# A change to a kernel

A Trainium2 kernel in raw Bass. Each change is traced through the code before it is run; then its result is given, and at the end why.

## The inputs

From the reference program:

~~~python
D_MODEL = 1024
BATCH = 1
SEQ = 128
DEPTH = 1
DEC_BATCH = 1
DEC_SEQ = 512
PAST_LEN = 128
GRID_W = 64
D_MIX = D_MODEL
GLA_HEADS = 4
GLA_WIDTH = D_MIX // 2
GLA_DV = GLA_WIDTH // GLA_HEADS
GLA_DK = GLA_DV // 2
GLA_LOWRANK = 16
GLA_GATE_NORM = 16.0
GLA_CHUNK = 64
SGU_WIDTH = D_MIX - GLA_WIDTH
SGU_GROUPS = 4
SGU_CH = SGU_WIDTH // SGU_GROUPS
SGU_CHUNK = 128
N_EXPERTS = 16
EC_CAPACITY_FACTOR = 2
D_EXPERT = 2048
EPS = 1e-6
QK_W = GLA_HEADS * GLA_DK
OFF_Q = 0
OFF_K = OFF_Q + QK_W
OFF_V = OFF_K + QK_W
OFF_G = OFF_V + GLA_WIDTH
OFF_AF = OFF_G + GLA_WIDTH
OFF_AB = OFF_AF + GLA_LOWRANK
OFF_U = OFF_AB + GLA_LOWRANK
OFF_SV = OFF_U + SGU_WIDTH
D_IN = OFF_SV + SGU_WIDTH
kernel_name = "hybrid_gla_sgu_ecmoe_diffusion_step"
_drawn_inputs = setup_inputs
def setup_inputs(seed: int = 0) -> dict:
    key = jax.random.key(seed)
    ks = jax.random.split(key, 32)
    f32 = jnp.float32
    nrm = lambda i, shape, s: jax.random.normal(ks[i], shape, f32) * s
    st_shape = (DEC_BATCH, DEPTH, GLA_HEADS, GLA_DK, GLA_DV)
    return {
        "x_prompt": nrm(0, (BATCH, SEQ, D_MODEL), 1.0),
        "x_sample": nrm(1, (DEC_BATCH, DEC_SEQ, D_MODEL), 1.0),
        "state_gla_fwd": nrm(2, st_shape, 0.5),
        "state_gla_bwd": nrm(3, st_shape, 0.5),
        "c": nrm(4, (DEC_BATCH, D_MODEL), 1.0),
        "c_ctx": nrm(5, (D_MODEL,), 1.0),
        "ada_w": nrm(6, (DEPTH, D_MODEL, 6 * D_MODEL), 0.5 * D_MODEL ** -0.5),
        "ada_b": nrm(7, (DEPTH, 6 * D_MODEL), 0.02),
        "norm1_w": 1.0 + nrm(8, (DEPTH, D_MODEL), 0.02),
        "w_in": nrm(9, (DEPTH, D_MODEL, D_IN), D_MODEL ** -0.5),
        "gla_wa2_f": nrm(10, (DEPTH, GLA_LOWRANK, QK_W), GLA_LOWRANK ** -0.5),
        "gla_ba_f": nrm(11, (DEPTH, QK_W), 0.1),
        "gla_wa2_b": nrm(12, (DEPTH, GLA_LOWRANK, QK_W), GLA_LOWRANK ** -0.5),
        "gla_ba_b": nrm(13, (DEPTH, QK_W), 0.1),
        "gla_norm_w": 1.0 + nrm(14, (DEPTH, GLA_DV), 0.02),
        "sgu_norm_w": 1.0 + nrm(15, (DEPTH, SGU_WIDTH), 0.02),
        "sgu_ws": nrm(16, (DEPTH, SGU_GROUPS, SGU_CHUNK, SGU_CHUNK), SGU_CHUNK ** -0.5),
        "sgu_bs": 1.0 + nrm(17, (DEPTH, SGU_GROUPS, SGU_CHUNK), 0.02),
        "w_out": nrm(18, (DEPTH, D_MIX, D_MODEL), D_MIX ** -0.5),
        "norm2_w": 1.0 + nrm(19, (DEPTH, D_MODEL), 0.02),
        "router_w": nrm(20, (DEPTH, D_MODEL, N_EXPERTS), D_MODEL ** -0.5),
        "exp_w1": nrm(21, (DEPTH, N_EXPERTS, D_MODEL, D_EXPERT), D_MODEL ** -0.5),
        "exp_w3": nrm(22, (DEPTH, N_EXPERTS, D_MODEL, D_EXPERT), D_MODEL ** -0.5),
        "exp_w2": nrm(23, (DEPTH, N_EXPERTS, D_EXPERT, D_MODEL), D_EXPERT ** -0.5),
        "final_norm_w": 1.0 + nrm(24, (D_MODEL,), 0.02),
    }
def setup_inputs(seed=0):
    import zlib
    import numpy as np
    out = dict(_drawn_inputs(seed))
    spreads = {}
    factors = {'state_gla_fwd': 8.0,
     'state_gla_bwd': 8.0,
     'gla_norm_w': 8.0,
     'sgu_norm_w': 8.0,
     'sgu_bs': 8.0,
     'norm2_w': 8.0,
     'final_norm_w': 2.873}
    for name, (base, spread) in spreads.items():
        noise = np.random.default_rng([zlib.crc32(name.encode()), seed]).standard_normal(out[name].shape)
        drawn = base * np.exp(spread * noise) if base else spread * noise
        out[name] = __import__('jax').numpy.asarray(drawn.astype(out[name].dtype))
    for name, factor in factors.items():
        out[name] = (out[name] * factor).astype(out[name].dtype)
    return out
~~~

## The kernel

This version passes the check below. Parts that the changes do not touch are left out, as marked.

~~~python
from contextlib import ExitStack
import numpy as np
import concourse.bass as bass
from concourse import mybir
ALU = mybir.AluOpType
ACT = mybir.ActivationFunctionType
F32 = mybir.dt.float32
I32 = mybir.dt.int32
U32 = mybir.dt.uint32
AX_X = mybir.AxisListType.X
P = 128
D = 1024
KT = D // P
SAMPLE, PROMPT = 512, 128
TILES = (SAMPLE + PROMPT) // P
ST = SAMPLE // P
TOK = SAMPLE + PROMPT
HEADS, DK, DV = 4, 64, 128
CH = 64
CHUNKS = TOK // CH
SCH = SAMPLE // CH
# ... lines 22 to 26 left out
CAP_S, CAP_P = 2 * SAMPLE // EXPERTS, 2 * PROMPT // EXPERTS
# ... lines 28 to 35 left out
CHUNK_F = 4096
RING = 6
TRUNK_RING = 3
# ... lines 39 to 44 left out
def shape_constants():
    j = np.arange(P)[:, None]
    i = np.arange(P)[None, :]
    same = (j // CH) == (i // CH)
# ... lines 49 to 51 left out
    keep = np.broadcast_to((np.arange(TOK) % CH != 0).astype(np.float32), (P, TOK))
# ... lines 53 to 62 left out
FRONT = {("cvec",): 1, ("posC",): 4, ("posR", 0): 5, ("posR", 1): 6, ("posR", 2): 7, ("posR", 3): 0, ("vec",): 1, ("adaF", 0): 1, ("adaG", 0): 6,
         ("xT", 0): 2, ("adaF", 1): 7, ("xT", 1): 3, ("adaG", 1): 6, ("xT", 2): 4, ("xT", 3): 5, ("qkS", 0): 1, ("qkS", 1): 2, ("qkS", 2): 0,
# ... lines 65 to 71 stand in the diff
    names = list(FRONT)
    names += [("qkP",), ("wsT",)]
# ... lines 74 to 79 left out
    names += [("sv", 0), ("sum", 9), ("sv", 1), ("mix", 0), ("o", 0)] + [(name, t - i) for t in range(2, TILES) for i, name in enumerate(("sv", "mix"))]
    names += [("bias_two",), ("mT", 0)]
# ... lines 82 to 102 stand in the diff
        bank = FRONT.get(name, PLACED.get(name))
        if bank is None:
# ... lines 105 to 108 left out
JOB, TRUNK_IN_BANK = job_numbers()
# ... lines 110 to 115 left out
PART = 32
PADDED = 3 * PART
PARTS = 3
EXPERT_CHUNKS = [(which, k2) for k2 in range(KT // 2) for which in range(2)]
ADA = [("ada", 512 * c) for c in range(12)]
EXTRA = ("first", "second")
TRUNK_CHUNKS = [(ADA[0], 0), (ADA[1], 1), (("in", COL_QK), 2), (ADA[2], "first"), (ADA[3], "second"), (ADA[4], 0), (("in", COL_V), 1),
# ... lines 123 to 129 left out
    before = [i for i in range(n) if CHUNK_SLOT[i] == slot]
# ... lines 131 to 134 left out
def trunk_kernel(nc, x_prompt, x_sample, s0_f, s0_b, c, c_ctx, ada_w, ada_b, norm1_w, w_in, wa2_f, ba_f,
                 wa2_b, ba_b, gla_norm_w, sgu_norm_w, sgu_ws, sgu_bs, w_out, norm2_w, router_w, w1, w3, w2,
                 final_norm_w, table, pos_row, pos_col, y_prompt, y_sample, new_f, new_b):
    with ExitStack() as ctx:
        def sb(name, cols):
            return ctx.enter_context(nc.sbuf_tensor(name, [P, cols], F32))
        def sem(name):
            return ctx.enter_context(nc.semaphore(name))
# ... lines 143 to 164 left out
        hT = feat[:].rearrange("p (k n) -> p k n", k=KT)
# ... lines 166 to 171 left out
        up = TRUNK_RING * CHUNK_F
# ... lines 173 to 176 left out
        att = ring[:, up + 10240:up + 11264].rearrange("p (b h n) -> p b h n", b=2, h=HEADS)
# ... lines 178 to 188 left out
        gate1_rows = both[:, 5120:7168].rearrange("p (w d) -> p w d", w=2)
# ... lines 190 to 198 left out
        out_tmp = both[:, 9216:10240].rearrange("p (b n) -> p b n", b=2)
# ... lines 200 to 232 left out
        slot_quarter = both[:, 7794:7842].bitcast(U32).rearrange("p (r e) -> p r e", r=PARTS)
# ... lines 234 to 275 left out
        h_turned = [sem(f"h_turned{part}") for part in range(PARTS)]
# ... lines 277 to 280 left out
        mod_first_ready = sem("mod_first_ready")
        gate1_zeroed = sem("gate1_zeroed")
# ... lines 283 to 289 stand in the diff
        ones_ready = sem("ones_ready")
        last_loaded = sem("last_loaded")
# ... lines 292 to 360 left out
        s_ready = sem("s_ready")
# ... lines 362 to 364 left out
        x1_ready = sem("x1_ready")
# ... lines 366 to 381 left out
        def bank(n):
            return psum[:, n % BANKS, :]
        def wait_filled(eng, n):
            eng.wait_ge(psum_filled[n % BANKS], n // BANKS + 1)
        def wait_stored(eng, n):
            eng.wait_ge(psum_stored[n % BANKS], n // BANKS + 1)
        def wait_bank_free(pe, n):
            if n >= BANKS:
                wait_stored(pe, n - BANKS)
        def filled(ins, n):
            ins.then_inc(psum_filled[n % BANKS], 1)
        def stored(ins, n):
            ins.then_inc(psum_stored[n % BANKS], 1)
# ... lines 395 to 457 left out
        def _(sp):
# ... lines 459 to 464 left out
            for c, (piece, loaded) in enumerate(first_pieces):
                if c == 0:
                    for kt, owns in enumerate(((ada_first_loaded, ada_first_loaded), (ada_second_loaded, loaded))):
                        for half, own in enumerate(owns):
                            sp.dma_start(piece.rearrange("p (k s n) -> p k s n", k=KT, s=2)[:, :, half, P * kt:P * (kt + 1)],
                                         ada_k[:, :, D * half + P * kt:D * half + P * (kt + 1)]).then_inc(own, 16)
                for half, own in enumerate((ada_shift_loaded[c], loaded) if c > 0 else ()):
                    sp.dma_start(piece.rearrange("p (k s n) -> p k s n", k=KT, s=2)[:, :, half, :],
                                 ada_k[:, :, D * half + 256 * c:D * half + 256 * (c + 1)]).then_inc(own, 16)
# ... lines 474 to 477 left out
            def load_expert_chunk(m, expert):
                slot = EXPERT_SLOT[m % RING]
                if m < 8:
                    which, k2 = EXPERT_CHUNKS[m]
# ... lines 482 to 487 left out
            for n, ((name, col), slot) in enumerate(TRUNK_CHUNKS):
# ... lines 489 to 503 left out
                if n == 14:
                    sp.wait_ge(fin_ready, 1)
                    sp.dma_start(new_f[0, 0].rearrange("h d e -> d h e"), fin[0:DK, :, :]).then_inc(state_saved, 16)
                    sp.dma_start(new_b[0, 0].rearrange("h d e -> d h e"), fin[DK:P, :, :]).then_inc(state_saved, 16)
# ... lines 508 to 538 left out
        def _(pool):
# ... lines 540 to 544 left out
            for gr in range(4):
                lo = gr * PART
                pool.dma_start(a_up[lo:lo + LOWRANK, :, 0:DK], wa2_f[0].rearrange("r (h n) -> r h n", n=DK)).then_inc(wa_loaded, 16)
                pool.dma_start(a_up[lo + LOWRANK:lo + 2 * LOWRANK, :, DK:P], wa2_b[0].rearrange("r (h n) -> r h n", n=DK))\
# ... lines 549 to 553 left out
            pool.dma_start(sgu_b, sgu_bs.rearrange("a g n -> a (g n)").to_broadcast([P, 512])).then_inc(sguw_loaded, 16)
# ... lines 555 to 559 left out
            nc.gpsimd.memset(att, 0.0).then_inc(pool_zeroed, 1)
# ... lines 561 to 563 left out
            def double_diagonal(t):
                wait_stored(pool, JOB["attF", t])
                wait_stored(pool, JOB["attB", t])
                nc.gpsimd.tensor_tensor(att[:, t % 2, :, :], att[:, t % 2, :, :], twice_diag[:, None, :].to_broadcast([P, HEADS, P]), ALU.mult)\
                    .then_inc(att_ready, 1)
            def save_rows(t):
                pool.wait_ge(x1_ready, t + 1)
# ... lines 571 to 573 left out
            def gather(expert):
                for part in range(PARTS):
# ... lines 576 to 590 left out
            wait_filled(pool, JOB["mT", 0])
            clear_gate2(1)
            double_diagonal(2)
            for t in range(ST):
                save_rows(t)
                if t + 3 < TILES:
# ... lines 597 to 616 stand in the diff
            pool.wait_ge(slots_ready, 2)
            pool.indirect_dma_start(out=xe_rows_p, out_offset=None, in_=xn2_dram,
                                    in_offset=bass.IndirectOffsetOnAxis(ap=slot_first_p[0:CAP_P, 0:1], axis=0)).then_inc(gathered_p, 16)
            gather(1)
            for half in range(2):
                pool.dma_start(final_half[half * CAP_S:(half + 1) * CAP_S, :],
                               final_norm_w[512 * half:512 * (half + 1)].rearrange("(a n) -> a n", a=1).to_broadcast([CAP_S, 512]))\
# ... lines 624 to 652 left out
        def _(pe):
            def ada_product(c5, steps=range(2)):
# ... lines 655 to 659 left out
                for i in steps:
# ... lines 661 to 799 left out
            for name, lo, hi in (("aS", 0, SAMPLE), ("aP", SAMPLE, TOK)):
                n = JOB[name,]
                wait_bank_free(pe, n)
                for i in range(2):
                    for gr in range(4):
                        kt = 4 * i + gr
                        mm = nc.tensor.matmul(bank(n)[gr * PART:(gr + 1) * PART, 0:hi - lo], w_a[:, kt, :], hT[:, kt, lo:hi],
# ... lines 807 to 810 left out
            for hd in range(HEADS):
                n = JOB["zS", hd]
                wait_bank_free(pe, n)
                filled(nc.tensor.matmul(bank(n), a_up[:, hd, :], aT[:, 0:SAMPLE], start=True, stop=True), n)
            n = JOB["zP",]
            wait_bank_free(pe, n)
            for hd in range(HEADS):
                mm = nc.tensor.matmul(bank(n)[:, hd * P:(hd + 1) * P], a_up[:, hd, :], aT[:, SAMPLE:TOK], start=True, stop=True)
# ... lines 819 to 825 left out
            for t in range(TILES):
# ... lines 827 to 830 left out
                for hd in range(HEADS):
                    mm = nc.tensor.transpose(bank(n)[:, hd * P:(hd + 1) * P], kdT[:, hd, t * P:(t + 1) * P], ident)
                filled(mm, n)
            for t in range(TILES):
# ... lines 835 to 839 left out
                for hd in range(HEADS):
                    for half, n in enumerate(jobs):
                        rows = slice(half * CH, (half + 1) * CH)
                        mm = nc.tensor.matmul(bank(n)[:, hd * P:(hd + 1) * P], kd[rows, t, hd, :],
                                              v[rows, t, hd * P:(hd + 1) * P], start=True, stop=True)
                        if hd == HEADS - 1:
                            filled(mm, n)
            def gate2_products():
                pe.wait_ge(gate2_step, 4 * KT)
                n = JOB["g2",]
                wait_bank_free(pe, n)
                for half in range(2):
                    for w in range(2):
                        at = PART * (2 * half + w)
                        mm = nc.tensor.matmul(bank(n)[at:at + PART, :], ones.to_broadcast([P, PART]), gate2_sums(half, w), start=True, stop=True)
                filled(mm, n)
            def attention(t):
                jobs = (JOB["attF", t], JOB["attB", t])
                for n in jobs:
# ... lines 859 to 866 stand in the diff
                n = JOB["o", t]
                wait_bank_free(pe, n)
                pe.wait_ge(att_ready, t + 1)
                for hd in range(HEADS):
                    o = bank(n)[:, hd * P:(hd + 1) * P]
                    vh = v[:, t, hd * P:(hd + 1) * P]
                    nc.tensor.matmul(o, att[:, t % 2, hd, :], vh, start=(hd == 0), stop=False, skip_group_check=True)
                for hd in range(HEADS):
                    o = bank(n)[:, hd * P:(hd + 1) * P]
                    for half in range(2):
                        ck = 2 * t + half
                        mm = nc.tensor.matmul(o[half * CH:(half + 1) * CH, :], q[:, hd, ck * CH:(ck + 1) * CH],
                                              states[:, ck, hd, :], start=False, stop=True, skip_group_check=True)
                filled(mm, n)
# ... lines 881 to 888 left out
            def gate1_products():
# ... lines 890 to 892 left out
                for w in range(2):
                    for half in range(2):
                        at = PART * (2 * w + half)
                        mm = nc.tensor.matmul(bank(n)[at:at + PART, :], ones.to_broadcast([P, PART]), gate1_sums[:, w, half * 512:(half + 1) * 512],
                                              start=True, stop=True)
                filled(mm, n)
            def gate_channels(gr):
# ... lines 900 to 902 left out
                for kt in range(KT):
                    mm = nc.tensor.matmul(bank(n), w[:, kt, gr * P:(gr + 1) * P], hT[:, kt, 0:SAMPLE], start=(kt == 0), stop=(kt == KT - 1))
                filled(mm, n)
            def gate_channels_prompt():
# ... lines 907 to 909 left out
                for gr in range(GROUPS):
                    for kt in range(KT):
                        mm = nc.tensor.matmul(bank(n)[:, gr * P:(gr + 1) * P], w[:, kt, gr * P:(gr + 1) * P], hT[:, kt, SAMPLE:TOK],
# ... lines 913 to 930 left out
            gla_out(0)
# ... lines 932 to 934 left out
            def spare_products(name, at, count):
                wait_bank_free(pe, JOB[(name,) + at])
                for i in range(count):
                    nc.tensor.matmul(bank(JOB[(name,) + at])[:, 0:3 * P], ident, consts[:, 0:3 * P], start=True, stop=True)
            def mix_turn(t):
                pe.wait_ge(o_ready, t + 1)
                n = JOB["mT", t]
                wait_bank_free(pe, n)
# ... lines 943 to 960 stand in the diff
                pe.wait_ge(x1_ready, t + 1)
                for half in range(2):
                    n = JOB["hT", t, half]
                    wait_bank_free(pe, n)
                    for j in range(4):
                        kt = 4 * half + j
                        mm = nc.tensor.transpose(bank(n)[:, j * P:(j + 1) * P], by_row(x[:, t, :])[:, kt, :], ident)
                    filled(mm, n)
            def route_parts(t):
                n = JOB["lgT", t]
                wait_bank_free(pe, n)
                wait_stored(pe, JOB["hT", t, 0])
                wait_stored(pe, JOB["hT", t, 1])
# ... lines 974 to 979 left out
            def route_sum(t):
                w = 0 if t < ST else 1
                n = JOB["logit", t]
                wait_bank_free(pe, n)
                wait_stored(pe, JOB["lgT", t])
# ... lines 985 to 991 left out
            def route_bias():
# ... lines 993 to 995 left out
                for w in range(2):
                    mm = nc.tensor.matmul(bank(n)[:, w * EXPERTS:(w + 1) * EXPERTS], ident[0:2, w:w + 1].to_broadcast([2, P]), bias_two,
# ... lines 998 to 1001 left out
            route_bias_sums()
            mix_turn(0)
# ... lines 1004 to 1019 stand in the diff
                if t == 3:
                    pe.wait_ge(router_amp_ready, 1)
# ... lines 1022 to 1034 stand in the diff
            for t in range(2):
                three = probs[:, t:t + 3, :].rearrange("p t e -> p (t e)")
                mm = nc.tensor.transpose(bank(n)[0:PART + EXPERTS, t * P:(t + 1) * P], three, ident)
            filled(mm, n)
            def sample_slots():
                pe.wait_ge(top_rows_ready, 1)
# ... lines 1041 to 1049 stand in the diff
                wait_bank_free(pe, n)
                for j in range(4):
                    kt = 4 * half + j
# ... lines 1053 to 1059 stand in the diff
                pe.wait_ge(probs_ready, 2)
                n = JOB["pP",]
                wait_bank_free(pe, n)
                filled(nc.tensor.transpose(bank(n)[0:EXPERTS, 0:P], probs[:, ST, 0:EXPERTS], ident), n)
            def all_slots():
# ... lines 1065 to 1070 left out
            def prompt_rows():
# ... lines 1072 to 1078 left out
            def expert_products(expert, first=False, last=False):
                def up(which, part, kt, w):
                    role = f"{('R1', 'R3')[which]}_{part}"
                    if kt == 0:
                        wait_role_free(pe, role, expert)
                    for f4 in range(4):
                        mm = nc.tensor.matmul(role_bank(role)[f4 * PART:(f4 + 1) * PART, :], xe[:, kt, part * PART:(part + 1) * PART],
                                              w[:, kt % 2, f4 * 512:(f4 + 1) * 512], start=(kt == 0), stop=(kt == KT - 1))
                    if kt == KT - 1:
                        role_filled(mm, role)
                    return mm
                def up_chunk(which, k2):
                    return wait_expert_chunk(pe, EXPERT_CHUNKS.index((which, k2)), expert).rearrange("p (k n) -> p k n", k=2)
# ... lines 1092 to 1110 left out
                    return wait_expert_chunk(pe, 8 + i, expert).rearrange("p (k n) -> p k n", k=4)
                if not first:
# ... lines 1113 to 1136 stand in the diff
                for part, which in [(part, which) for which in range(2) for part in range(PARTS - 1)] + [(PARTS - 1, 0), (PARTS - 1, 1)]:
                    if part == 0:
                        w_last[which] = up_chunk(which, KT // 2 - 1)
                    for kt in (KT - 2, KT - 1):
                        up(which, part, kt, w_last[which])
                wait_role_free(pe, "Y_A", expert)
                wait_role_free(pe, "Y_B", expert)
                for part in range(PARTS - 1):
                    pe.wait_ge(h_turned[part], expert + 1)
                if last:
                    down_sample(0, down_chunk(0))
                    pe.wait_ge(h_turned[PARTS - 1], expert + 1)
# ... lines 1149 to 1155 left out
                for i in range(4):
# ... lines 1157 to 1159 left out
                    if i == 0:
                        pe.wait_ge(h_turned[PARTS - 1], expert + 1)
# ... lines 1162 to 1166 left out
            expert_products(0, first=True)
# ... lines 1168 to 1175 left out
        def _(act):
            steps = [0]
            def link(ins):
                steps[0] += 1
                ins.then_inc(act_step, 1)
                act.wait_ge(act_step, steps[0])
# ... lines 1182 to 1184 left out
            act.dma_start(vec_rows[V_BA:V_BA + HEADS, DK:P], ba_b.rearrange("a (h n) -> (a h) n", n=DK)).then_inc(vecs_loaded, 16)
            act.wait_ge(silu_c_zeroed, 1)
            nc.scalar.activation(stats[:, 159:160], silu_c[:, 0, 4:5], ACT.Silu)
            def store_ada_rows(first, end):
# ... lines 1189 to 1241 left out
            for m in range(5):
                n = JOB["qkS", m] if m < 4 else JOB["qkP",]
                wait_filled(act, n)
                for mm in ([m] if m < 4 else range(4)):
                    dst, scale = (q, DK ** -0.5) if mm < 2 else (k, 1.0)
                    for hh in range(2):
                        for half in range(2):
                            src = bank(n)[hh * DK:(hh + 1) * DK, :] if m < 4 else bank(n)[hh * DK:(hh + 1) * DK, mm * P:(mm + 1) * P]
                            hd = 2 * (mm % 2) + hh
# ... lines 1251 to 1278 left out
            for t in range(TILES):
                n = JOB["kd", t]
                wait_filled(act, n)
                stored(nc.scalar.copy(kd[:, t, :, :], bank(n).rearrange("p (h n) -> p h n", h=HEADS)), n)
            act.wait_ge(qe_ready, 1)
            act.wait_ge(ke_ready, 1)
            for ck in range(CHUNKS):
# ... lines 1286 to 1288 left out
                if ck < SCH:
                    moves = [(slice(0, DK), ck + 1)] * (ck + 1 < SCH) + [(slice(DK, P), ck - 1)] * (ck > 0)
                    dsts = [(rows, states[rows, to, :, :]) for rows, to in moves]
                elif ck == SCH:
                    dsts = [(slice(0, DK), states[0:DK, SCH + 1, :, :]), (slice(DK, P), fin[DK:P, :, :])]
                else:
                    dsts = [(slice(0, DK), fin[0:DK, :, :]), (slice(DK, P), states[DK:P, SCH, :, :])]
                for rows, dst in dsts:
                    ins = nc.scalar.copy(dst, src[rows])
                stored(ins, n)
            wait_filled(act, JOB["g1",])
            for gr in range(GROUPS):
# ... lines 1301 to 1304 left out
                if gr == 0:
                    n = JOB["g1",]
                    wait_filled(act, n)
                    for w in range(2):
                        for half in range(2):
                            at = PART * (2 * w + half)
                            for to in range(0, P, PART):
                                ins = nc.scalar.copy(gate1_rows[to:to + PART, w, half * 512:(half + 1) * 512], bank(n)[at:at + PART])
# ... lines 1313 to 1316 left out
            def mix_store(t):
                n = JOB["mT", t]
                wait_filled(act, n)
                if t >= 2:
                    wait_filled(act, JOB["out", t - 2, 1])
                stored(nc.scalar.activation(mixT[:, t % 2, :, :], bank(n).rearrange("p (k n) -> p k n", k=4), ACT.Identity,
                                            bias=0.0, scale=vecs[:, V_GLAW:V_GLAW + 1]), n)
# ... lines 1324 to 1332 stand in the diff
                n = JOB["o", t]
                wait_filled(act, n)
                if t >= 3:
                    wait_filled(act, JOB["mT", t - 2])
                stored(nc.scalar.copy(o_rows(t), bank(n)), n)
                act.wait_ge(o_recip, t + 1)
                nc.scalar.activation(stats[:, 108:112], stats[:, 104:108], ACT.Sqrt).then_inc(o_rs, 1)
            def h2_store(t):
                n = JOB["hT", t, 0]
                wait_filled(act, n)
                if t > 0:
                    wait_filled(act, JOB["lgT", t - 1])
                stored(nc.scalar.copy(h2T[:, 0:4, :], bank(n).rearrange("p (k n) -> p k n", k=4)), n)
# ... lines 1346 to 1351 left out
                if t == 1:
                    o_store(0)
# ... lines 1354 to 1372 stand in the diff
            wait_filled(act, JOB["out", ST - 1, 1])
            act.wait_ge(state_saved, 32)
            for half in range(2):
                own = slice(2 * half * PART, (2 * half + 1) * PART)
                for to in (2 * half, 2 * half + 1):
                    nc.scalar.copy(gate2_s[PART * to:PART * (to + 1)], bank(n)[own])
                own = slice((2 * half + 1) * PART, (2 * half + 2) * PART)
# ... lines 1380 to 1391 stand in the diff
            nc.scalar.activation(logits[:, ST:TILES], logits[:, ST:TILES], ACT.Exp).then_inc(exp_ready, 1)
            act.wait_ge(router_amp_ready, 1)
            n = JOB["XS", 1]
# ... lines 1395 to 1400 left out
            def expert_work(expert):
# ... lines 1402 to 1407 left out
                for part in range(PARTS):
# ... lines 1409 to 1427 left out
        def _(dve):
            steps = [0]
            def link(ins):
                steps[0] += 1
                ins.then_inc(vec_step, 1)
                dve.wait_ge(vec_step, steps[0])
            def mean_recip(out, sums, width, then, own=link):
                own(nc.vector.tensor_scalar(out, sums, 1.0 / width, EPS, ALU.mult, ALU.add))
# ... lines 1436 to 1458 left out
            def sum_ada(c5):
# ... lines 1460 to 1462 left out
                rows = chunk(slot).rearrange("p (k n) -> p k n", k=KT)
# ... lines 1464 to 1469 left out
                first = 2 * KT * (c5 - 4)
# ... lines 1471 to 1481 left out
            def store_sum(c5):
                base, i = (SHIFT2, 1) if c5 < 8 else (SCALE2, 2)
                own, other = (slice(64 * half, 64 * half + 64) for half in (c5 % 2, 1 - c5 % 2))
# ... lines 1485 to 1490 left out
                nc.vector.tensor_copy(mod[own, base:base + KT, 1], sum_turned[other, :, 0]).then_inc(sum_moved, 1)
# ... lines 1492 to 1570 left out
            cum4 = cum.rearrange("p (m n) -> p m n", n=CH)
            z4 = z.rearrange("p (m n) -> p m n", n=CH)
            rem4 = rem.rearrange("p (m n) -> p m n", n=CH)
            total = stats[:, 40:80]
            link(nc.vector.tensor_copy(total, cum4[:, :, CH - 1]))
            tot_b = stats[:, 40:80, None].to_broadcast([P, HEADS * CHUNKS, CH])
            link(nc.vector.tensor_tensor(cum4[DK:P], tot_b[DK:P], cum4[DK:P], ALU.subtract))
            nc.vector.tensor_tensor(cum4[DK:P], cum4[DK:P], z4[DK:P], ALU.add).then_inc(cum_ready, 1)
# ... lines 1579 to 1581 left out
            k2 = k.rearrange("p h n -> p (h n)")
# ... lines 1583 to 1587 left out
            nc.vector.tensor_tensor(rem, k2, rem, ALU.mult).then_inc(kdT_ready, 1)
            dve.wait_ge(exp_neg, 1)
            dve.wait_ge(kdT_ready, 1)
            nc.vector.tensor_tensor(k2, k2, cum, ALU.mult).then_inc(ke_ready, 1)
# ... lines 1592 to 1599 left out
            link(nc.vector.memset(states[0:DK, SCH, :, :], 0.0))
            link(nc.vector.memset(states[DK:P, SCH + 1, :, :], 0.0))
# ... lines 1602 to 1605 left out
            def advance(rows, dst, src, ck):
                for hd in range(HEADS):
                    ins = nc.vector.scalar_tensor_tensor(dst[rows, hd, :], src[rows, hd, :], chunk_decay[rows, hd, ck:ck + 1],
                                                         dst[rows, hd, :], ALU.mult, ALU.add)
                return ins
            lower, upper = slice(0, DK), slice(DK, P)
# ... lines 1612 to 1616 left out
            def mask(t):
                for name, m in (("attF", mask_f), ("attB", mask_b)):
                    n = JOB[name, t]
                    wait_filled(dve, n)
                    if name == "attB":
# ... lines 1622 to 1629 stand in the diff
                link(nc.vector.tensor_tensor(squares, ot, ot, ALU.mult))
                link(nc.vector.tensor_reduce(stats[:, 104:108], squares.rearrange("p (g n) -> p g n", g=HEADS), AX_X, ALU.add))
# ... lines 1632 to 1634 left out
                link(nc.vector.tensor_tensor(o3, o3, stats[:, 108:112, None].to_broadcast([P, HEADS, P]), ALU.mult))
# ... lines 1636 to 1640 left out
            def mix_store(t):
                n = JOB["mix", t]
                wait_filled(dve, n)
                for gr in range(GROUPS):
                    cols = slice(gr * P, (gr + 1) * P)
                    ins = nc.vector.scalar_tensor_tensor(sgu_sq[:, cols], bank(n)[:, cols], vecs[:, V_SGUW + gr:V_SGUW + gr + 1],
                                                         sgu_b[:, cols], ALU.mult, ALU.add)
                stored(ins, n)
                wait_stored(dve, n)
                nc.vector.tensor_tensor(s[:, t, :], s[:, t, :], sgu_sq, ALU.mult).then_inc(s_ready, 1)
                dve.wait_ge(s_ready, t + 1)
            def second_amps():
                link(nc.vector.scalar_tensor_tensor(amp2, mod[:, SCALE2:SCALE2 + KT, :], 1.0,
                                                    vecs2[:, 0, :, None].to_broadcast([P, KT, 2]), ALU.add, ALU.mult))
                dve.wait_ge(router_loaded, 16)
                for w in range(2):
                    ins = nc.vector.tensor_tensor(router_amp[:, :, w, :], router, amp2[:, :, w:w + 1].to_broadcast([P, KT, EXPERTS]), ALU.mult)
                ins.then_inc(router_amp_ready, 1)
            dve.wait_ge(sguw_loaded, 16)
            for t in range(TILES):
# ... lines 1661 to 1667 left out
                nc.vector.tensor_tensor(sv3, sv3, stats[:, 84:88, None].to_broadcast([P, GROUPS, P]), ALU.mult)\
                    .then_inc(sgu_vn_ready, 1)
                if t >= 1:
                    mix_store(t - 1)
                if t == 1:
# ... lines 1673 to 1677 left out
                    nc.vector.tensor_tensor(fold.rearrange("p (a n) -> p a n", a=2), ident[:, None, 0:CAP_S].to_broadcast([P, 2, CAP_S]),
                                            ident[:, None, CAP_S:P].to_broadcast([P, 2, CAP_S]), ALU.add).then_inc(fold_ready, 1)
            def residual(t, half):
                w = 0 if t < ST else 1
                n = JOB["out", t, half]
                cols = slice(half * 512, (half + 1) * 512)
                wait_filled(dve, n)
                stored(nc.vector.tensor_tensor(out_tmp[:, half, :], bank(n), gate1_rows[:, w, cols], ALU.mult), n)
                wait_stored(dve, n)
                ins = nc.vector.tensor_tensor(x[:, t, cols], x[:, t, cols], out_tmp[:, half, :], ALU.add)
                if half == 0:
                    return
                ins.then_inc(x1_ready, 1)
# ... lines 1691 to 1693 left out
            def store_route(t):
                n = JOB["hT", t, 1]
                wait_filled(dve, n)
                if t > 0:
                    wait_filled(dve, JOB["lgT", t - 1])
                stored(nc.vector.tensor_copy(h2T[:, 4:8, :], bank(n).rearrange("p (k n) -> p k n", k=4)), n)
            def store_logit_parts(t):
                n = JOB["lgT", t]
                wait_filled(dve, n)
                if t > 0:
                    wait_filled(dve, JOB["logit", t - 1])
# ... lines 1705 to 1711 left out
            def sum_gate2(half, first, end):
# ... lines 1713 to 1717 left out
                rows = chunk(slot).rearrange("p (k n) -> p k n", k=KT)
# ... lines 1719 to 1758 left out
            def softmax(lo, hi):
# ... lines 1760 to 1763 left out
                nc.vector.tensor_tensor(part, part, top[:, :, None].to_broadcast([P, n, EXPERTS]), ALU.subtract).then_inc(max_ready, 1)
# ... lines 1765 to 1768 left out
                nc.vector.tensor_tensor(probs[:, lo:hi, 0:EXPERTS], part, total[:, :, None].to_broadcast([P, n, EXPERTS]), ALU.mult)\
                    .then_inc(probs_ready, 1)
            def top_round(work, r, name=None, last=False):
                eight = slice(8 * r, 8 * r + 8)
                rows = slice(0, work.shape[0])
                values = work if name is None else bank(JOB[name,])[rows, 0:work.shape[1]]
                if name is not None:
                    wait_filled(dve, JOB[name,])
                link(nc.vector.max(top_val[rows, eight], values))
                ins = nc.vector.max_index(top_at[rows, eight], top_val[rows, eight], values)
# ... lines 1779 to 1781 left out
                ins = nc.vector.match_replace(out=work, in_to_replace=top_val[rows, eight], in_values=values, imm_value=-1.0)
# ... lines 1783 to 1794 left out
            wait_stored(dve, JOB["logit", ST - 1])
            softmax(0, ST)
            for r in range(rounds_s):
                top_round(work_s, r, "pS" if r == 0 else None, last=(r == rounds_s - 1))
# ... lines 1799 to 1803 left out
            nc.vector.copy_predicated(top_rows[:, 0, 0:CAP_S], half_mask.bitcast(I32), first_at).then_inc(top_rows_ready, 1)
            n = JOB["slotsS",]
            wait_filled(dve, n)
            stored(nc.vector.tensor_copy(slot_first_s, bank(n)[:, 0:EXPERTS]), n)
# ... lines 1808 to 1813 stand in the diff
                first, end = parts[0][0].start, parts[-1][0].stop
                src = src[:, 0:4 * (end - first)].rearrange("p (k n) -> p k n", k=4)
                for slots, w in parts:
                    shape = [P, 4, slots.stop - slots.start]
                    ins = nc.vector.tensor_tensor(xe[:, kt, slots], src[:, :, slots.start - first:slots.stop - first],
                                                  amp2[:, kt, w:w + 1].to_broadcast(shape), ALU.mult)
                own(ins)
                for slots, w in parts:
                    shape = [P, 4, slots.stop - slots.start]
                    ins = nc.vector.tensor_tensor(xe[:, kt, slots], xe[:, kt, slots],
                                                  mod[:, SHIFT2 + 4 * half:SHIFT2 + 4 * half + 4, w:w + 1].to_broadcast(shape), ALU.add)
                return ins
            def sample_rows():
                n = JOB["XS", 0]
# ... lines 1828 to 1834 left out
            wait_stored(dve, JOB["logit", ST])
# ... lines 1836 to 1844 left out
            for part in range(PARTS - 1):
                nc.vector.scalar_tensor_tensor(top_rows[:, 5 + part, :].rearrange("p (a n) -> p a n", a=4),
                                               top_rows[:, 0, None, part * PART:(part + 1) * PART].to_broadcast(shape), 4.0, quarter_at.to_broadcast(shape),
                                               ALU.mult, ALU.add)
            shape = [EXPERTS, 2, CAP_S]
            nc.vector.scalar_tensor_tensor(top_rows[:, 8, :].rearrange("p (a n) -> p a n", a=2), top_rows[:, 0, None, 0:CAP_S].to_broadcast(shape),
                                           2.0, quarter_at[:, 0:2, 0:1].to_broadcast(shape), ALU.mult, ALU.add)
            shape = [EXPERTS, 4, CAP_P]
            for twice in range(2):
                at = slice(twice * CAP_P, (twice + 1) * CAP_P)
                nc.vector.scalar_tensor_tensor(top_rows[:, 7, :].rearrange("p (a n) -> p a n", a=4)[:, :, at],
                                               top_rows[:, 0, None, CAP_S:SLOTS].to_broadcast(shape), 4.0, quarter_at.to_broadcast(shape),
# ... lines 1857 to 1864 left out
            nc.vector.tensor_copy(slot_quarter, bank(n)[:, 5 * EXPERTS:8 * EXPERTS].rearrange("p (r e) -> p r e", r=PARTS))
# ... lines 1866 to 1910 left out
            def expert_work(expert, last=False):
# ... lines 1912 to 1948 left out
                for odd in range(2):
                    rows = slice(2 * PART * odd, 2 * PART * (odd + 1))
# ... lines 1951 to 1953 left out
                for half in range(2):
                    rows, cols = slice(PART * half, PART * (half + 1)), slice(512 * half, 512 * (half + 1))
# ... lines 1956 to 1963 left out
                for half in range(2):
                    rows, cols = slice(CAP_S * half, CAP_S * (half + 1)), slice(512 * half, 512 * (half + 1))
# ... lines 1966 to 1994 left out
~~~

## The check

Each version is built for the chip and then run in the instruction-level simulator with its race detector on. The run must end, and the outputs must be finite and agree with the reference within bounds. A version can fail by a data race, a semaphore race, a deadlock, NaN or inf, wrong values, a read of memory that it has not written, or a refusal by the build. The simulator fills memory that was never written with NaN and refuses most reads of bytes that still belong to an earlier tile.

## Change 1, to the kernel above

~~~diff
--- before.py
+++ after.py
@@ -65,7 +65,7 @@
          ("qkS", 3): 3, ("adaR", 1): 6, ("adaT", 1): 7, ("xT", 4): 4, ("xT", 5): 5, ("adaR", 2): 6, ("adaT", 2): 7, ("xTp", 0): 6,
          ("xTp", 1): 7, ("xT", 6): 4, ("xT", 7): 5, ("adaR", 3): 6, ("adaT", 3): 7}
 SUMMED = range(4, 10)
-PLACED = {("hT", ST - 1, 0): 1, ("hT", ST - 1, 1): 2, ("logit", ST - 2): 7, ("lgT", ST - 1): 4, ("logit", ST - 1): 5, ("mT", ST): 7, ("pS",): 2, ("out", ST, 0): 0, ("out", ST, 1): 1,
+PLACED = {("hT", ST - 1, 0): 1, ("hT", ST - 1, 1): 2, ("logit", ST - 2): 7, ("lgT", ST - 1): 4, ("logit", ST - 1): 5, ("pS",): 2, ("out", ST, 0): 0, ("out", ST, 1): 1,
           ("slotsS",): 7, ("g2",): 6, ("hT", ST, 0): 5, ("hT", ST, 1): 4, ("lgT", ST): 7, ("XS", 0): 2, ("XS", 1): 6, ("logit", ST): 5,
           ("pP",): 5, ("slots",): 5, ("XP",): 6}
 def job_numbers():
@@ -82,21 +82,21 @@
     for t in range(2, TILES + 1):
         if t < TILES:
             names += [("attF", t), ("attB", t)]
+        names += [("o", t - 1)]
         if t == 2:
             names += [("mix", ST)]
-        names += [("o", t - 1)] + ([("logit", t - 4)] if t >= 4 else []) + [("out", t - 2, 0)]
+        names += ([("logit", t - 4)] if t >= 4 else []) + [("out", t - 2, 0)]
         if t == 2:
             names += [("bias",)]
-        if t < TILES:
-            names += [("mT", t - 1)]
+        names += [("mT", t - 1)]
         if t >= 3:
             names += [("hT", t - 3, 0), ("hT", t - 3, 1)]
         names += [("out", t - 2, 1)]
         if t >= 3:
             names += [("lgT", t - 3)]
-    names += [("hT", ST - 1, 0), ("hT", ST - 1, 1), ("g2",), ("logit", ST - 2), ("lgT", ST - 1), ("logit", ST - 1)]
-    names += [("mT", ST), ("pS",), ("out", ST, 0), ("slotsS",), ("out", ST, 1)]
-    names += [("XS", 0), ("XS", 1), ("hT", ST, 0), ("hT", ST, 1), ("lgT", ST), ("logit", ST)]
+    names += [("g2",), ("hT", ST - 1, 0), ("hT", ST - 1, 1), ("logit", ST - 2), ("lgT", ST - 1), ("logit", ST - 1)]
+    names += [("out", ST, 0), ("pS",), ("slotsS",), ("out", ST, 1)]
+    names += [("hT", ST, 0), ("hT", ST, 1), ("XS", 0), ("XS", 1), ("lgT", ST), ("logit", ST)]
     names += [("pP",), ("slots",), ("XP",)]
     numbers, in_bank, turn = {}, [0] * BANKS, 4
     for name in names:
@@ -283,7 +283,6 @@
         gate2_bias_loaded = [sem(f"gate2_bias_loaded{half}") for half in range(2)]
         gate2_zeroed = sem("gate2_zeroed")
         gate2_step = sem("gate2_step")
-        residual_step = sem("residual_step")
         gate1_bias_loaded = sem("gate1_bias_loaded")
         ada_step = sem("ada_step")
         sum_moved = sem("sum_moved")
@@ -597,20 +596,10 @@
                     double_diagonal(t + 3)
             wait_filled(pool, JOB["o", ST])
             nc.gpsimd.memset(xe[:, :, SLOTS:PADDED], 0.0).then_inc(xe_zeroed, 1)
-            cols = [slice(half * 512, (half + 1) * 512) for half in range(2)]
-            def prompt_gate(half):
-                wait_stored(pool, JOB["out", ST, half])
-                nc.gpsimd.tensor_tensor(out_tmp[:, half, :], out_tmp[:, half, :], gate1_rows[:, 1, cols[half]], ALU.mult).then_inc(residual_step, 1)
-            prompt_gate(0)
-            pool.wait_ge(residual_step, 1)
-            nc.gpsimd.tensor_tensor(x[:, ST, cols[0]], x[:, ST, cols[0]], out_tmp[:, 0, :], ALU.add).then_inc(residual_step, 1)
             pool.wait_ge(xn2_saved, 16 * ST)
             wait_stored(pool, JOB["slotsS",])
             pool.indirect_dma_start(out=xe_rows[0:CAP_S, :], out_offset=None, in_=xn2_dram[0:SAMPLE, :],
                                     in_offset=bass.IndirectOffsetOnAxis(ap=slot_first_s[0:CAP_S, 0:1], axis=0)).then_inc(gathered, 16)
-            prompt_gate(1)
-            pool.wait_ge(residual_step, 3)
-            nc.gpsimd.tensor_tensor(x[:, ST, cols[1]], x[:, ST, cols[1]], out_tmp[:, 1, :], ALU.add).then_inc(x1_ready, 1)
             save_rows(ST)
             pool.dma_start(final_w, final_norm_w.rearrange("(a n) -> a n", a=1).to_broadcast([P, D])).then_inc(final_loaded, 16)
             pool.wait_ge(xn2_saved, 16 * TILES)
@@ -859,8 +848,11 @@
                     wait_bank_free(pe, n)
                 for hd in range(HEADS):
                     for d, n in enumerate(jobs):
-                        mm = nc.tensor.matmul(bank(n)[:, hd * P:(hd + 1) * P], k[d * DK:(d + 1) * DK, hd, t * P:(t + 1) * P],
-                                              q[d * DK:(d + 1) * DK, hd, t * P:(t + 1) * P], start=True, stop=True)
+                        rows = slice(d * DK, (d + 1) * DK)
+                        for half in range(2):
+                            own = slice((2 * t + half) * CH, (2 * t + half + 1) * CH)
+                            mm = nc.tensor.matmul(bank(n)[half * CH:(half + 1) * CH, hd * CH:(hd + 1) * CH], k[rows, hd, own], q[rows, hd, own],
+                                                  start=True, stop=True)
                         if hd == HEADS - 1:
                             filled(mm, n)
             def gla_out(t):
@@ -943,18 +935,20 @@
                 for j in range(HEADS):
                     mm = nc.tensor.transpose(bank(n)[:, j * P:(j + 1) * P], o_rows(t)[:, j * P:(j + 1) * P], ident)
                 filled(mm, n)
-            def mix_out(t, half, behind=None):
-                wait_stored(pe, JOB["mT", t])
-                pe.wait_ge(s_ready, t + 1)
+            def mix_out(t, half, behind=None, steps=range(KT)):
                 w = wait_trunk_chunk(pe, CHUNK_OF["out", 512 * half])
                 n = JOB["out", t, half]
-                wait_bank_free(pe, n)
-                for kt in range(KT):
+                if steps[0] == 0:
+                    wait_stored(pe, JOB["mT", t])
+                    pe.wait_ge(s_ready, t + 1)
+                    wait_bank_free(pe, n)
+                for kt in steps:
                     mix = mixT[:, t % 2, kt, :] if kt < HEADS else s[:, t, (kt - HEADS) * P:(kt - HEADS + 1) * P]
                     mm = nc.tensor.matmul(bank(n), mix, w[:, kt, :], start=(kt == 0), stop=(kt == KT - 1))
                     if behind is not None and kt == behind[0]:
                         behind[1]()
-                filled(mm, n)
+                if steps[-1] == KT - 1:
+                    filled(mm, n)
             def by_row(rows):
                 return rows.rearrange("p (m k) -> p k m", k=KT)
             def route_turn(t):
@@ -1004,16 +998,15 @@
             for t in range(2, TILES + 1):
                 if t < TILES:
                     attention(t)
+                gla_out(t - 1)
                 if t == 2:
                     mix_channels(ST)
-                gla_out(t - 1)
                 if t >= 4:
                     route_sum(t - 4)
                 mix_out(t - 2, 0)
                 if t == 2:
                     route_bias()
-                if t < TILES:
-                    mix_turn(t - 1)
+                mix_turn(t - 1)
                 if t >= 3:
                     route_turn(t - 3)
                 mix_out(t - 2, 1)
@@ -1022,13 +1015,14 @@
                     pe.wait_ge(group_sum_ready, 1)
                 if t >= 3:
                     route_parts(t - 3)
+            gate2_products()
             route_turn(ST - 1)
             route_sum(ST - 2)
-            gate2_products()
+            mix_out(ST, 0, steps=range(0, 1))
             route_parts(ST - 1)
+            mix_out(ST, 0, steps=range(1, 2))
             route_sum(ST - 1)
-            mix_turn(ST)
-            spare_products("hT", (ST, 0), 1)
+            mix_out(ST, 0, steps=range(2, 5))
             pe.wait_ge(probs_ready, 1)
             n = JOB["pS",]
             wait_bank_free(pe, n)
@@ -1041,9 +1035,12 @@
                 n = JOB["slotsS",]
                 wait_bank_free(pe, n)
                 filled(nc.tensor.transpose(bank(n)[:, 0:EXPERTS], top_rows[:, 0, :], ident[0:EXPERTS, 0:EXPERTS]), n)
-            mix_out(ST, 0)
-            mix_out(ST, 1, (4, sample_slots))
-            spare_products("lgT", (ST,), 3)
+            mix_out(ST, 0, steps=range(5, KT))
+            mix_out(ST, 1)
+            spare_products("lgT", (ST,), 2)
+            sample_slots()
+            spare_products("lgT", (ST,), 4)
+            route_turn(ST)
             pe.wait_ge(gathered, 16)
             for half in range(2):
                 n = JOB["XS", half]
@@ -1053,7 +1050,6 @@
                     mm = nc.tensor.transpose(bank(n)[:, j * CAP_S:(j + 1) * CAP_S], by_row(xe_rows[0:CAP_S, :])[:, kt, :],
                                              ident[0:CAP_S, 0:CAP_S])
                 filled(mm, n)
-            route_turn(ST)
             pe.wait_ge(xe_zeroed, 1)
             wait_stored(pe, JOB["XS", 0])
             def prompt_probs():
@@ -1113,24 +1109,23 @@
                     pe.wait_ge(xe_ready, expert)
                 if first:
                     behind = {(0, 0, 0): [lambda: route_parts(ST)], (0, 0, 1): [lambda: route_sum(ST)], (0, 1, 0): [prompt_probs],
-                              (1, 0, 1): [all_slots], (1, 1, 1): [prompt_rows]}
-                    for k2 in range(2):
+                              (1, 0, 1): [all_slots], (2, 0, 0): [prompt_rows]}
+                    ahead = EXPERT_CHUNKS[:5]
+                    for which, k2 in ahead:
                         if k2 == 2:
                             wait_stored(pe, JOB["XS", 1])
-                        for which in range(2):
-                            w = up_chunk(which, k2)
-                            for kt in (2 * k2, 2 * k2 + 1):
-                                for r in (0, 1):
-                                    up(which, r, kt, w)
-                                for work in behind.get((k2, which, kt % 2), ()):
-                                    work()
+                        w = up_chunk(which, k2)
+                        for kt in (2 * k2, 2 * k2 + 1):
+                            for r in (0, 1):
+                                up(which, r, kt, w)
+                            for work in behind.get((k2, which, kt % 2), ()):
+                                work()
                     wait_stored(pe, JOB["XP",])
-                    wait_stored(pe, JOB["XS", 1])
                 for k2 in range(KT // 2 - 1):
                     for which in range(2):
                         w = up_chunk(which, k2)
                         for kt in (2 * k2, 2 * k2 + 1):
-                            for r in ((2,) if first and k2 < 2 else range(PARTS)):
+                            for r in ((2,) if first and (which, k2) in ahead else range(PARTS)):
                                 mm = up(which, r, kt, w)
                         mm.then_inc(w13_read, 1)
                 w_last = [None, None]
@@ -1324,9 +1319,10 @@
             def square(t):
                 act.wait_ge(x1_ready, t + 1)
                 nc.scalar.activation(xn2[:, t, :], x[:, t, :], ACT.Square, accum_out=stats[:, 96:97]).then_inc(x1_squared, 1)
-            def scale_rows(t):
+            def root(t):
                 act.wait_ge(x1_recip, t + 1)
                 nc.scalar.activation(x1_scale[:, t:t + 1], stats[:, 97:98], ACT.Sqrt).then_inc(x1_rs, 1)
+            def scale_rows(t):
                 act.wait_ge(x1_rs, t + 1)
                 nc.scalar.activation(xn2[:, t, :], x[:, t, :], ACT.Copy, scale=x1_scale[:, t:t + 1]).then_inc(xn2_ready, 1)
             def o_store(t):
@@ -1354,19 +1350,19 @@
             mix_store(0)
             for t in range(2, TILES + 1):
                 o_store(t - 1)
-                if t < TILES:
-                    mix_store(t - 1)
+                mix_store(t - 1)
                 if t >= 3:
                     h2_store(t - 3)
                 square(t - 2)
                 if t < TILES:
+                    root(t - 2)
                     scale_rows(t - 2)
             h2_store(ST - 1)
-            scale_rows(ST - 1)
+            root(ST - 1)
             nc.scalar.activation(stats[:, 157:158], x1_scale[:, 0:1], ACT.Exp)
             act.wait_ge(max_ready, 1)
             nc.scalar.activation(logits[:, 0:ST], logits[:, 0:ST], ACT.Exp).then_inc(exp_ready, 1)
-            mix_store(ST)
+            scale_rows(ST - 1)
             nc.scalar.activation(stats[:, 126:127], x1_scale[:, 0:1], ACT.Sqrt)
             n = JOB["g2",]
             wait_filled(act, n)
@@ -1380,12 +1376,9 @@
                 for to in (half, half + 2):
                     ins = nc.scalar.copy(gate2_p[PART * to:PART * (to + 1)], bank(n)[own])
             stored(ins, n)
-            for half in range(2):
-                n = JOB["out", ST, half]
-                wait_filled(act, n)
-                stored(nc.scalar.copy(out_tmp[:, half, :], bank(n)), n)
             square(ST)
             h2_store(ST)
+            root(ST)
             scale_rows(ST)
             nc.scalar.activation(stats[:, 127:128], x1_scale[:, 0:1], ACT.Exp)
             act.wait_ge(max_ready, 2)
@@ -1622,8 +1615,11 @@
                         wait_stored(dve, JOB["attF", t])
                     elif t >= 2:
                         wait_filled(dve, JOB["o", t - 2])
-                    stored(nc.vector.copy_predicated(att[:, t % 2, :, :], m[:, None, :].to_broadcast([P, HEADS, P]),
-                                                     bank(n).rearrange("p (h n) -> p h n", h=HEADS)), n)
+                    for half in range(2):
+                        own = slice(half * CH, (half + 1) * CH)
+                        ins = nc.vector.copy_predicated(att[own, t % 2, :, own], m[own, None, own].to_broadcast([CH, HEADS, CH]),
+                                                        bank(n)[own, 0:HEADS * CH].rearrange("p (h n) -> p h n", h=HEADS))
+                    stored(ins, n)
             def head_norm(t):
                 ot, squares = o_rows(t), keep[:, 0:512] if t == 0 else o_sq
                 wait_stored(dve, JOB["o", t])
@@ -1808,6 +1804,8 @@
             wait_stored(dve, n)
             nc.vector.tensor_tensor(top_rows[:, 1, 0:CAP_S], own_val, half_val, ALU.max).then_inc(slots_ready, 1)
             nc.vector.tensor_tensor(top_rows[:, 1, CAP_S:P], own_val, half_val, ALU.max)
+            residual(ST, 0)
+            residual(ST, 1)
             xe_parts = ((slice(0, CAP_S), 0), (slice(CAP_S, SLOTS), 1))
             def modulate(src, half, own, parts=xe_parts):
                 kt = slice(4 * half, 4 * half + 4)
~~~

### Trace

1. Hunks in order.
 - `PLACED` loses `("mT", ST): 7`, so that job takes a bank by the default rule.
 - The job name list: `("o", t-1)` now precedes `("mix", ST)`, `("mT", t-1)` is listed for t = 5 too, `g2` precedes `hT` of tile ST-1, `("mT", ST)` leaves the tail, and `XS` follows `hT` of tile ST.
 - `residual_step` and the pool's prompt residual (`prompt_gate`, two adds into `x[:, ST]`, the `x1_ready` increment) go.
 - PE attention: 64x64 diagonal blocks, bank columns 0:256.
 - `mix_out` takes `steps`.
 - PE loop and tail reordered: `gla_out`, `mix_turn(ST)`, `gate2_products`, split `mix_out(ST, 0)`, both `spare_products("lgT", ...)`, `sample_slots`, `route_turn(ST)`.
 - Expert 0: `ahead = EXPERT_CHUNKS[:5]`.
 - ACT: `root` split from `scale_rows`, `mix_store(ST)` moved into the loop, `out` copies removed.
 - DVE: `mask` by halves, `residual(ST, 0)` and `residual(ST, 1)` after `slots_ready`.

2. Attention blocks. With t = 2, half = 1, `own` is tokens 320:384, and the product lands in bank rows 64:128, columns `hd*64:(hd+1)*64`. Rows are keys and columns queries, as before. Do two row tiles write one bank? For a given bank d is fixed, so the row group (partitions `d*64` on) is fixed, and the halves differ only in column tile. The PSUM page of the Trainium skill allows different column tiles in one bank. No product accumulates here, so each `start=True` harms nothing.

3. The matching `mask` reads `bank(n)[own, 0:256]` as [64, 4, 64] into `att[own, t % 2, :, own]`, with `m[own, None, own]` broadcast to [64, 4, 64]. Shapes agree and all operands start at partition 0 or 64. Who writes the off-diagonal blocks of `att`? `nc.gpsimd.memset(att, 0.0)` clears both buffers, and `double_diagonal` only multiplies zeros there. The reduced write leaves them zero.

4. Removed semaphore and pool code. `residual_step` was awaited only in the removed block, at 1 and 3. `x1_ready` had its fifth increment from the pool; now `ins.then_inc(x1_ready, 1)` in `residual(ST, 1)` gives it. `stored` for `("out", ST, half)` was ACT's; now it is given in `residual`, once for each half. With t = ST, `w` is 1, so `gate1_rows[:, 1]` is used, as in `prompt_gate`. Lines 1691 to 1693 are left out, so where tile ST's reciprocal is issued cannot be seen; nothing is inferred from it.

5. Loop at t = 5. PE issues `gla_out(4)`, `route_sum(1)`, `mix_out(3, 0)`, `mix_turn(4)`, `route_turn(2)`, `mix_out(3, 1)`, `route_parts(2)`. ACT's `mix_store(4)` writes `mixT[:, 0]` and waits for `out` 2, half 1, which PE fills at t = 4. The last reader of that buffer, tile 2, has then finished. No cycle appears. The DVE lines for tile 4's `head_norm` are not printed.

6. `mix_out(ST, 0)` in pieces: `range(0, 1)`, `range(1, 2)`, `range(2, 5)`, `range(5, 8)`. The waits for `mT`, `s_ready` and the free bank happen with `steps[0] == 0`, `start` only at kt 0, `stop` and `filled` only at kt 7. Between pieces PE writes `lgT` 3 (bank 4), `logit` 3 (bank 5) and `pS` (bank 2), while `out` ST half 0 is in bank 0. No other `start` clears bank 0's bits, so the sum survives.

7. Tail bank sequences from `PLACED` and the new list. Bank 5: `logit` 3, `hT` ST half 0, `logit` ST, `pP`, `slots`. Bank 4: `lgT` 3, `hT` ST half 1. Bank 2: `hT` 3 half 1, `pS`, `XS` 0. Bank 6: `g2`, `XS` 1, `XP`. Bank 7: `logit` 2, `slotsS`, `lgT` ST. PE's real fills keep these orders.

8. The spare products. New PE order is `mix_out(ST, 1)`, `spare_products("lgT", (ST,), 2)`, `sample_slots()`, `spare_products("lgT", (ST,), 4)`. The helper begins with `wait_bank_free(pe, JOB[(name,) + at])`. What does that wait for? For n it calls `wait_stored(pe, n - BANKS)`, the job just before `lgT` ST in bank 7. The names after `slotsS` and before `lgT` ST are `out` ST 1 (bank 1), `hT` ST (5 and 4) and `XS` (2 and 6). None is in bank 7, so the awaited job is `slotsS`. The numbering lines 105 to 108 are left out, but `bank(n)` is `n % BANKS` and the thresholds are `n // BANKS + 1`, so n - 8 is the previous job of the bank.

9. Who stores `slotsS`? DVE: `wait_filled(dve, n)` then `stored(nc.vector.tensor_copy(slot_first_s, bank(n)[:, 0:EXPERTS]), n)`. Who fills it? PE, inside `sample_slots`: `filled(nc.tensor.transpose(bank(n)[:, 0:EXPERTS], top_rows[:, 0, :], ...), n)`. That call stands behind the first spare products on the same PE stream. PE waits for DVE's store, DVE waits for PE's fill, and PE cannot reach it.

10. Can another increment meet the wait? `psum_stored[7]` counts one store for each bank 7 job, and the threshold needs the store of `slotsS` itself. Its successor in the bank, `lgT` ST, is filled later still in `route_parts(ST)`. Removing `mT` ST from bank 7 shifts `lgT` ST and every count after it alike. The default rule could put other jobs in bank 7 only at their own list positions, which are before the tail. So nothing else raises it to the threshold ahead of PE's wait. In the old order `sample_slots` ran inside `mix_out(ST, 1, (4, sample_slots))`, ahead of the spare products, so the same wait could pass there.

11. Rest, briefly. `ahead` is (0,0), (1,0), (0,1), (1,1), (0,2); the `XS` 1 wait comes at k2 = 2, before kt 4 of `xe` is read, and the later loop skips parts 0 and 1 for exactly those five chunks. Pool's first gather waits for the `slotsS` store too, so it joins the stall, and `residual(ST, 0)` on DVE stands behind the same fill.

12. Weighing: attention, mask, residual move and split accumulation close on printed lines. The PE wait in the first `spare_products("lgT", (ST,), 2)` depends on a fill that PE issues after it, on every schedule. The forecast is a hang of PE, DVE and Pool at that point, with no earlier fault found in the printed lines.

Verdict before the run: it deadlocks (chance of passing: 3 in 100).

### Result

The version deadlocked.

~~~text
DeadlockException: Deadlock detected!
simulate(): machine quiescent with 24 timeline(s) still parked — deadlock:
  core 0 I-118: parked on SemWait { wait: SyncWait { sync_type: semaphore, id: 176, ant_name: Some("gathered"), wait_mode: sem_ge_imm, wait_value: Some(16), wait_reg: None }, receive_overhead_ns: 0 }
  core 0 I-1677: parked on SemWait { wait: SyncWait { sync_type: semaphore, id: 115, ant_name: Some("psum_stored7"), wait_mode: sem_ge_imm, wait_value: Some(20), wait_reg: None }, receive_overhead_ns: 29 }
  core 0 I-3043: parked on SemWait { wait: SyncWait { sync_type: semaphore, id: 235, ant_name: Some("x1_ready"), wait_mode: sem_ge_imm, wait_value: Some(5), wait_reg: None }, receive_overhead_ns: 8 }
  core 0 I-332: parked on SemWait { wait: SyncWait { sync_type: semaphore, id: 115, ant_name: Some("psum_stored7"), wait_mode: sem_ge_imm, wait_value: Some(20), wait_reg: None }, receive_overhead_ns: 8 }
  core 0 I-3979: parked on SemWait { wait: SyncWait { sync_type: semaphore, id: 107, ant_name: Some("psum_filled7"), wait_mode: sem_ge_imm, wait_value: Some(20), wait_reg: None }, receive_overhead_ns: 7 }
[cut]
~~~

## Trying a fix

Steps 8 and 9 found it: I-1677 or I-332, parked on `psum_stored7` at 20, matches PE in the first `spare_products`; the other is likely Pool. I-3979's `psum_filled7` at 20 is DVE awaiting the `slotsS` fill. `("hT", ST, 0)` needs only bank 5's stored `logit` 3.

~~~diff
--- before.py
+++ after.py
@@ -1038,5 +1038,5 @@
             mix_out(ST, 0, steps=range(5, KT))
             mix_out(ST, 1)
-            spare_products("lgT", (ST,), 2)
+            spare_products("hT", (ST, 0), 2)
             sample_slots()
             spare_products("lgT", (ST,), 4)
~~~

The first spare products now wait for the store of `logit` 3, already needed before `probs_ready`, so PE reaches `sample_slots`. The second spare call can wait for the `slotsS` store because its fill precedes it. Bank 5 is overwritten by `hT` ST later, and the counts stay the same. The risk is a fault in the moved prompt residual or its left-out reciprocal lines, which the hang could have hidden. Chance of passing: 80 in 100.

The patched version passed the check.

The run confirms that the stall is gone and that no other fault shows in the check; the patched version was not run on a chip. It cures the fault: the two products wait for a bank whose earlier job PE has already filled. Both fillers and every part of the change stay, and no order is added. The later `lgT` call follows `sample_slots()`, so no other place needs mending.

## Why change 1 failed

The rule comes from the code: a stream must not wait on a store that needs its own later fill. Before the change `sample_slots` ran inside `mix_out(ST, 1, (4, sample_slots))`, ahead of the `lgT` spare products, so their bank wait could be met. A chip would hang too: by the overview page of the Trainium skill, engines synchronise only through semaphores, and no other increment stands in for the missing store.

The trace in hindsight. The forecast of a deadlock was right, and steps 8 and 9 decided it. Step 11 agrees with the waits on `gathered` and `x1_ready`.

One step overreaches. Step 7 says "PE's real fills keep these orders" for lists that include `slots` and `XP`, but the bodies of `all_slots` and `prompt_rows` are left out, so neither fill is printed. Step 8's numbering and step 10's default placing also rested on left-out lines; the equal thresholds in the message fit their reading. Step 4 left open where tile ST's reciprocal is issued. The patched version passes, so in the simulator that reciprocal is no obstacle.

To carry over. When a change moves a wait for a free PSUM bank ahead of other work on the same engine, find the job that held the bank before, and check that whatever its store needs from that engine is issued ahead of the wait.
